# A change to a kernel

A Trainium2 kernel in raw Bass. Each change is traced through the code before it is run; then its result is given, and at the end why.

## The inputs

From the reference program:

~~~python
D_MODEL = 1024
BATCH = 1
SEQ = 1024
DEPTH = 2
DEC_BATCH = 8
DEC_SEQ = 4
PAST_LEN = 8192
PAGE_SIZE = 128
N_EVEN = (DEPTH + 1) // 2
N_ODD = DEPTH // 2
H_A = 4
DK_A = 128
DV_A = 128
CONV_W = 4
CHUNK_A = 64
G_B = 4
DG_B = 128
CHUNK_B = 128
H_C = 4
DK_C = 128
DV_C = 256
CHUNK_C = 64
D_FF = 4 * D_MODEL
EPS = 1e-6
QK_A = H_A * DK_A
V_A = H_A * DV_A
CONV_CH = 2 * QK_A + V_A
W_B = G_B * DG_B
D_IN_EVEN = CONV_CH + V_A + 2 * H_A + 2 * W_B
D_MIX_EVEN = V_A + W_B
QK_C = H_C * DK_C
V_C = H_C * DV_C
D_IN_ODD = 2 * QK_C + V_C + 2 * H_C + V_C
kernel_name = 'hybrid_gdn_sgu_mlstm_step'
~~~

The reference program's inputs, by name, type and shape:

~~~text
x_prompt: float32 [1, 1024, 1024]
x_sample: float32 [8, 4, 1024]
state_gdn: float32 [1, 8, 4, 128, 128]
state_gdn_conv: float32 [1, 8, 3, 1536]
state_mlstm_c: float32 [1, 8, 4, 128, 256]
state_mlstm_n: float32 [1, 8, 4, 128]
state_mlstm_m: float32 [1, 8, 4]
norm_g: float32 [2, 4, 1024]
w_in_even: float32 [1, 1024, 3080]
conv_w: float32 [1, 4, 1536]
a_log: float32 [1, 4]
dt_bias: float32 [1, 4]
gdn_norm_g: float32 [1, 128]
sgu_norm_g: float32 [1, 4, 128]
sgu_w: float32 [1, 4, 128, 128]
sgu_b: float32 [1, 4, 128]
w_out_even: float32 [1, 1024, 1024]
w_in_odd: float32 [1, 1024, 3080]
gate_b_odd: float32 [1, 8]
mlstm_norm_g: float32 [1, 256]
w_out_odd: float32 [1, 1024, 1024]
w_ff1: float32 [2, 1024, 4096]
w_ff2: float32 [2, 4096, 1024]
~~~

## The kernel

This version passes the check below. Parts that the changes do not touch are left out, as marked.

~~~python
from contextlib import ExitStack
import concourse.bass as bass
from concourse import mybir
F32 = mybir.dt.float32
F32R = mybir.dt.float32r
ALU = mybir.AluOpType
ACT = mybir.ActivationFunctionType
P = 128
D = 1024
KT = D // P
NP = 1024
NB, LS = 8, 4
NS = NB * LS
T = NP + NS
TILES = NP // P
H = 4
DFF = 4 * D
CONVW = 4
NCONV = 12
NCH = 24
# ... lines 21 to 25 left out
LEVELS = 7
LEVELS_S = 2
FG = 8
FK = 4
GN = (512, 512 + NS)
G0 = (0, 512)
PARTS = (((0, 512),), ((0, 272), (272, 272)))
PIECES = (4, 4)
# ... lines 34 to 41 stand in the diff
         ("post", 0, 1, 3, "A"), ("pre", 1, 1, 0, "A"), ("post", 1, 0, 1, "B"), ("pre", 1, 0, 2, "B"),
         ("post", 1, 1, 1, "B"), ("pre", 1, 1, 2, "B"), ("post", 1, 0, 3, "A"), ("post", 1, 1, 3, "B")]
PRE = [e for e, n in enumerate(NORMS) if n[0] == "pre"]
POST = [e for e, n in enumerate(NORMS) if n[0] == "post"]
# ... lines 46 to 55 left out
class Plan:
    def __init__(self):
        self.units, self.order, self.jobs = [], [], {}
        self.schedule()
        self.count()
    def unit(self, kind, l, g, a, k=0):
        u = len(self.units)
        self.units.append((kind, l, g, a, k))
        rows = [[("d", u, p)] for p in range(PIECES[g])]
# ... lines 65 to 72 left out
    def linear(self, kind, l, g, seq=None, gate=None):
        rows = []
        for i, c in enumerate(seq or range(NCH if kind == "in" else KT)):
            rows += self.unit(kind, l, g, c)
            if i == gate:
                rows[-1].append(("gate", l, g))
        return rows
    def ff(self, l, g, f0=0, f1=FG):
        rows = []
        for f in range(f0, f1):
            for k in range(FK):
                rows += self.unit("f1", l, g, f, k)
            for k in range(FK):
                rows += self.unit("f2", l, g, f, k)
        return rows
    def mix(self, rows, side):
        done = 0
        for i, row in enumerate(rows):
            self.order += row
            upto = (i + 1) * len(side) // len(rows)
            self.order += side[done:upto]
            done = upto
        self.order += side[done:]
    def norm(self, e, squares=True):
        kind = NORMS[e][0]
        out = [("sq", e, c) for c in range(KT)] if squares and e > 1 else []
        out += [("rx", e)] * (e < 2) + [("on", e)]
        nxt = e + 1 if kind == "post" and e < 14 else None
        for c in range(KT):
            out.append(("ap" if kind == "post" else "pr", e, c))
            if nxt is not None and c:
                out.append(("sq", nxt, c - 1))
        if nxt is not None:
            out.append(("sq", nxt, KT - 1))
            out += self.norm(nxt, False)
        return out
# ... lines 109 to 144 left out
    def ml(tiles):
        out = []
        for t in tiles:
            out += [("mx", t), ("rest",), ("rest",)]
            if t < TILES:
                out += [("m", t, s) for s in ("mA", "mB", "mC", "mD", "mE", "mF")]
            else:
                out += [("m", t, s) for s in ("mA", "mB", "mC")]
                for h in range(H):
                    out += [("ms", "num", h, 0), ("ms", "dc", h, 0), ("rest",), ("ms", "dc", h, 1), ("rest",)]
                out += [("ms", "end", 0, 0), ("rest",), ("rest",), ("m", t, "mF")]
        return out
    def schedule(self):
        add = self.order.extend
        rest = lambda n: [("rest",)] * n
# ... lines 160 to 171 stand in the diff
        side += [("gp", 1, 3)] + self.gdn(range(4, 8))[1:] + self.gdn_sample()
        rows = self.linear("out", 0, 0)
        for q in range(3):
            rows[8 * q + 7].append(("misc", f"tail{q}"))
        self.mix(rows, side[:22])
# ... lines 177 to 203 stand in the diff
                add([("yl", item[2])])
    def count(self):
        slot, last, rank = 0, {}, 0
        evac = {"act_evac": 0, "dve_evac": 0}
        begun, self.ends = set(), {}
        for item in self.order:
# ... lines 210 to 242 left out
            self.ends[item] = [(item[1], o) if item[0] == "d" else o for o in ended]
        self.in_rank, self.ff1_rank, self.after_conv = {}, {}, set()
# ... lines 245 to 251 stand in the diff
PLAN = Plan()
def build(nc, x_prompt, x_sample, state_gdn, state_gdn_conv, state_mlstm_c, state_mlstm_n, state_mlstm_m,
# ... lines 254 to 257 left out
    with ctx:
        sems = {}
        def S(name):
            if name not in sems:
                sems[name] = ctx.enter_context(nc.semaphore(name))
            return sems[name]
# ... lines 264 to 271 left out
        arena = sb("arena", [P, 12608])
# ... lines 273 to 276 left out
        hf2 = sb("hf2", [P, 2, GN[1]])
        xl = sb("xl", [P, 2, GN[1]])
        ident = sb("ident", [P, P])
# ... lines 280 to 291 left out
        par = sb("par", [P, P])
# ... lines 293 to 313 left out
        def carve(region, *shapes, at=0):
            out = []
            for shape in shapes:
                size = 1
                for s in shape:
                    size *= s
                v = region[:, at:at + size]
                if len(shape) > 1:
                    names = "abcd"[:len(shape)]
                    v = v.rearrange("p (" + " ".join(names) + ") -> p " + " ".join(names),
                                    **dict(zip(names, shape)))
                out.append(v)
                at += size
            assert at <= region.shape[1], at
            return out
        xc2, pout2, sgw_in, tails, csT, before3, tail_tm = carve(
            ffh, (2, XR), (2, GN[1]), (H, P), (NCONV, 27), (NCONV, 24), (NCONV, 3), (512,))
        def ACC(name, g):
            region = accA if name == "A" else arena
            return region[:, 0:KT * GN[g]].rearrange("p (k n) -> p k n", k=KT)
# ... lines 334 to 339 stand in the diff
            n = P if t < TILES else NS
            keys = ["X", "QH", "SQ", "RB", "DT", "QD", "XX", "RW", "KD", "RU", "VB"]
            shapes = [(NCH, n), (8, n), (8, n), (8, n), (H, n), (H, n), (2, 4, n)] + [(H, P)] * 4
# ... lines 343 to 368 left out
        def M4(i):
            return MB[:, i, :].rearrange("p (h n) -> p h n", h=4)
# ... lines 371 to 375 left out
        def tok(t):
            g = 0 if t < 4 else 1
            n = P if t < TILES else NS
            c0 = t * P - G0[g]
# ... lines 380 to 386 left out
        xd = [nc.dram_tensor(f"xd{g}", (KT, P, GN[g]), F32) for g in range(2)]
        w_in = [w_in_even, w_in_odd]
        w_out = [w_out_even, w_out_odd]
        spill_rank = {e: [x for x in PRE if NORMS[x][2] == NORMS[e][2]].index(e) + 1 for e in PRE}
        x_from = {e: max(x for x in PRE if x < e and NORMS[x][2] == NORMS[e][2]) for e in POST}
# ... lines 392 to 394 left out
        def mixed(name, v):
            return v + LEFT.get(name, 0)
        def evac_wait(eng, key):
            sem, v = PLAN.jobs[key]["read"]
            eng.wait_ge(S(sem), v)
        block = ctx.enter_context(nc.Block())
        @block.sync
        def _(sp):
            def x_load(t):
                if t >= 4:
                    sp.wait_ge(S("x_turned"), t - 3)
                    sp.wait_ge(S("x_squared"), t - 3)
# ... lines 407 to 410 left out
            sp.dma_start(x_tm[0:NS, 4, :], x_sample.rearrange("b s d -> (b s) d")).then_inc(S("x_loaded4"), 16)
            for u, (kind, l, g, a, k) in enumerate(PLAN.units):
# ... lines 413 to 416 left out
                else:
                    w = {"in": w_in[l][0], "out": w_out[l][0], "f1": w_ff1[l]}[kind] if kind != "f1" else w_ff1[l]
                    c0 = (a * FK + k) * P if kind == "f1" else a * P
# ... lines 420 to 422 left out
                if u >= 2:
                    sp.wait_ge(S("w_split"), u - 1)
                sp.dma_start(dst.rearrange("p (a b) -> p a b", a=src.shape[1]), src)\
                    .then_inc(S(f"w_loaded{u % 2}"), 16)
# ... lines 427 to 436 stand in the diff
                return pe.matmul(out, lhsT, rhs, start=start, stop=stop)
            def begin(key):
                for other in PLAN.jobs[key]["before"]:
                    evac_wait(pe, other)
# ... lines 441 to 444 left out
            def inputs_ready(kind, l, g, t):
                if kind == "in":
                    e = {(0, 0): 0, (0, 1): 1, (1, 0): 5, (1, 1): 9}[l, g]
                    pe.wait_ge(S("h_split"), KT * PRE.index(e) + t + 1)
                elif kind == "f1":
                    e = {(0, 0): 3, (0, 1): 7, (1, 0): 11, (1, 1): 13}[l, g]
                    pe.wait_ge(S("h_split"), KT * PRE.index(e) + t + 1)
                elif kind == "out" and t == 0:
                    pe.wait_ge(S("g_lo"), mixed("lo", GT[g][1]) if l else GT[g][1])
            def piece(u, p):
# ... lines 455 to 461 left out
                for i, (o, t) in enumerate(steps[p * per:(p + 1) * per]):
                    key = (u, o)
                    if o not in begun:
                        begun.add(o)
                        begin(key)
                    if kind == "f2" and k == 0 and o == 0:
                        first = PLAN.ff1_rank[u - FK]
                        pe.wait_ge(S("h1_split"), first + t + 1)
                    if a == 0 and k == 0 or kind != "f2" and a == 0 and k == 0:
                        inputs_ready(kind, l, g, t)
                    xh, xlow = (h1hi, h1lo) if kind == "f2" else (hhi[g], hlo[g])
                    bank = PLAN.jobs[key]["bank"]
                    end = max(b for a_, b in steps if a_ == o)
                    for n, (w, x) in enumerate(((whi, xh), (whi, xlow), (wlo, xh))):
                        for q, (c0, c1) in enumerate(PARTS[g]):
                            last = mm(DB[:, bank + q, 0:c1 - c0] if g == 0 else DB[:, bank + q, 0:272],
# ... lines 478 to 497 left out
            def misc(name):
# ... lines 499 to 536 left out
            def gate(l, g):
# ... lines 538 to 541 left out
                for i, t in enumerate(range(*GT[g])):
                    _, c, n = tok(t)
# ... lines 544 to 548 left out
            def gdn_prep(g, i):
                t0 = GT[g][0]
                if i == 1:
# ... lines 552 to 563 left out
                    if g:
                        smp = cols[0:NS, TILES, 5, :]
# ... lines 566 to 569 left out
                elif i == 2:
                    pe.wait_ge(S("gc_ready"), 2 * g + 1)
                    for j, t in enumerate(range(*GT[g])):
                        n = tok(t)[2]
                        b, c = (1, j * P) if t < TILES else (2, 0)
                        last = pe.transpose(MB[0:H, b, c:c + n], cols[0:n, t, 0, :], ident[0:n, 0:n])
                    last.then_inc(S("gc_rows"), 1)
            def gdn(t, step, q):
                m = gdn_map(t)
# ... lines 579 to 585 stand in the diff
                    w("sq")
                    if t in (0, 4):
# ... lines 588 to 632 left out
                elif step == "la":
                    for p in range(2):
                        w("inv", base + 2 * q - 1 + p)
# ... lines 636 to 650 stand in the diff
                    w("inv", base + 2 * lv)
                    for h in range(H):
                        last = mm(M4(3)[:, h, 0:n], m["RW"][0:n, h, :], m["XiT"](h))
# ... lines 654 to 717 left out
            def ml_prep(g, i):
# ... lines 719 to 726 left out
                elif i == 6:
                    pe.wait_ge(S("m_lw"), g + 1)
                    for j, t in enumerate(range(*GT[g])):
                        _, c, n = tok(t)
# ... lines 731 to 739 left out
            def ml(t, step):
# ... lines 741 to 829 left out
            def y_last(c):
                x = ACC("B", 1)
                pe.wait_ge(S("x_new"), KT * POST.index(15) + c + 1)
                if c == 0:
                    pe.wait_ge(S("y_cpA"), 4)
                    pe.wait_ge(S("y_cpB"), 4)
                for t in range(4, TILES):
                    last = pe.transpose(y_bank(t - 4, c // 4)[:, c % 4, :], x[:, c, tok(t)[1]], ident[:, :])
                if c % 4 == 3:
                    last.then_inc(S("y_turned"), 1)
                if c == KT - 1:
                    for k in range(2):
                        pe.wait_ge(S("y_cpA"), 6)
                        pe.wait_ge(S("y_cpB"), 6)
                        for q in range(4):
                            last = pe.transpose(y_bank(k, 0)[0:NS, q, :], x[:, 4 * k + q, tok(TILES)[1]], ident[:, :])
                    last.then_inc(S("y_turned"), 1)
# ... lines 847 to 874 left out
        def _(act):
            steps_done, logs = [0], [True]
            def A_(out, in_, func, **how):
                if func in (ACT.Ln, ACT.Exp) and not logs[0]:
                    act.preload_act_table_set("natural_log_exp_and_others")
                    logs[0] = True
                elif func in (ACT.Silu, ACT.Gelu, ACT.Sigmoid):
                    logs[0] = False
                return act.activation(out, in_, func, **how)
# ... lines 884 to 889 left out
            def hi(u):
# ... lines 891 to 895 left out
                A_(whi[:, u % 2, :], wst[:, u % 2, :], ACT.Copy).then_inc(S("w_hi"), 1)
            def done(key):
                act.wait_ge(S("job_done"), PLAN.jobs[key]["done"])
            def in_end(u, l, g, c):
                i = PLAN.in_rank[u]
                b, n = i % 2, GN[g]
                if l == 0 and c < NCONV:
                    ci = g * NCONV + c
                    if ci >= 2:
                        act.wait_ge(S("conv_done"), ci - 1)
# ... lines 906 to 908 left out
                    row, bank = xc2[:, ci % 2], PLAN.jobs[u, 0]["bank"]
                    if c == 0:
                        evac_wait(act, ("misc", "par"))
# ... lines 912 to 920 left out
                else:
                    if l == 0:
                        func = (ACT.Silu if c < 16 else ACT.Gelu) if g == 0 else ACT.Copy
                    else:
                        func = ACT.Copy if c < 16 else ACT.Sigmoid
                    if i >= 2:
# ... lines 927 to 933 stand in the diff
            def unit_end(key):
                u = key[0]
                kind, l, g, a, k = PLAN.units[u]
                if kind == "in":
                    in_end(u, l, g, a)
                elif kind == "out":
                    name = OUT_ACC[l, g]
                    if a == 0:
                        if (l, g) == (0, 0):
                            act.wait_ge(S("spilled0"), 16 * spill_rank[0])
# ... lines 944 to 949 left out
                    A_(like(ACC(name, g)[:, a, :], g), out_of(key, g), ACT.Copy).then_inc(S("act_evac"), 1)
                elif kind == "f1":
# ... lines 952 to 962 left out
                    evac_wait(act, key)
# ... lines 964 to 983 left out
            def misc(name):
# ... lines 985 to 1078 left out
            def gdn(t, step, q):
# ... lines 1080 to 1122 left out
                elif step == "kT":
                    w("kT")
                    w("vT")
                    for h in range(H):
                        last = A_(m["RU"][0:n, h, :], M4(3)[0:n, h, :], ACT.Copy, scale=cols[0:n, t, 1, h:h + 1])
                    s(last, "ru")
                    for h in range(H):
# ... lines 1130 to 1135 stand in the diff
                elif step == "vn":
                    w("vnew")
                    s(A_(m["VN"], M4(1), ACT.Copy), "vns")
# ... lines 1139 to 1154 left out
            def gdn_sample(step, j):
# ... lines 1156 to 1160 left out
                elif step == "end":
                    act.wait_ge(S("g_ofb"), TILES + 1)
                    A_(hhi[1][:, 4:8, tok(TILES)[1]], m["X"][:, 16:20], ACT.Copy).then_inc(S("g_hib"), 1)
                    out_squares(TILES)
            def ml_prep(g, i):
                if i == 0:
                    softplus("g_softplus", "z_ready", 2 + g)
                elif i == 1:
                    act.wait_ge(S(f"spilled{1 - g}"), 16 * spill_rank[(7, 11)[g]])
# ... lines 1170 to 1190 left out
            def ml(t, step):
                m = ml_map(t)
                g, c, n = tok(t)
                w = lambda name, v=t + 1: act.wait_ge(S("g_" + name), mixed(name, v))
                s = lambda ins, name: ins.then_inc(S("g_" + name), 1)
                if step == "mB":
                    w("bcW")
                    s(A_(m["E"], M4(3)[:, :, 0:n], ACT.Exp), "E")
                    w("dtu")
                    s(A_(m["WTm"][0:n], m["WTm"][0:n], ACT.Exp), "DTe")
                elif step == "mC":
                    w("vT")
                    for q in range(2):
                        last = A_(V1[0:n, 2 * q:2 * q + 2, 0:DV],
                                  MB[0:n, 1 + q, :].rearrange("p (h v) -> p h v", h=2), ACT.Copy)
                    s(last, "vb")
                elif step == "mD":
                    w("num")
                    for h in range(H):
                        A_(small[:, 1, h:h + 1], MB[:, h, DV:DV + 1], ACT.Abs)
                        last = A_(m["HN"][:, h], MB[:, h, 0:DV], ACT.Square, accum_out=small[:, 0, h:h + 1])
                    s(last, "oss")
                    head_rms(t, n)
                elif step == "mF":
                    w("ofa")
                    w("ofb")
                    s(A_(hhi[g][:, :, c], m["X"][:, 16:24], ACT.Copy), "hi")
# ... lines 1218 to 1221 left out
            def ml_sample(step, h, half):
                m = ml_map(TILES)
                if step == "num":
                    act.wait_ge(S("ms_num"), h + 1)
                    A_(m["HN"][0:NS, h], MB[0:NS, 0, 0:DV + 1], ACT.Copy).then_inc(S("ms_kept"), 1)
# ... lines 1227 to 1234 left out
            def y_out(t):
# ... lines 1236 to 1239 left out
                else:
                    act.wait_ge(S(f"cs_out{t % 2}"), 64)
                    act.wait_ge(S(f"cs_out{1 - t % 2}"), 64)
                A_(ystage[0:n, t % 2, 0:512], MB[0:n, 2 * (t % 2), :], ACT.Copy).then_inc(S("y_cpA"), 1)
            def y_last(c):
                if c % 4 < 3:
                    return
                half = c // 4
                act.wait_ge(S("y_turned"), 5 + half)
                for i in (0, 2):
                    if half == 0:
                        act.wait_ge(S(f"y_stored{i % 2}"), 32)
                    A_(ystage[:, i, half * 512:half * 512 + 512].rearrange("p (h n) -> p h n", h=4), y_bank(i, half),
                       ACT.Copy).then_inc(S("y_cpA"), 1)
                if half:
                    act.wait_ge(S("y_turned"), 7)
                    A_(ystage[0:NS, 4, 0:512].rearrange("p (h n) -> p h n", h=4), y_bank(0, 0)[0:NS], ACT.Copy)\
# ... lines 1257 to 1263 stand in the diff
                        hi(item[1] + 1)
                    for key in PLAN.ends[item]:
# ... lines 1266 to 1297 left out
        def _(dve):
            TT, STT = dve.tensor_tensor, dve.scalar_tensor_tensor
            steps_done = [0]
            def link(ins):
                steps_done[0] += 1
                ins.then_inc(S("dve_step"), 1)
                dve.wait_ge(S("dve_step"), steps_done[0])
# ... lines 1305 to 1308 left out
            def lo(u):
# ... lines 1310 to 1318 left out
            def h1_rest(u):
                f = PLAN.ff1_rank[u]
                _, l, g, a, k = PLAN.units[u]
                n = GN[g]
                r = relu2[:, f % 2, 0:n]
# ... lines 1324 to 1352 stand in the diff
                else:
                    dve.tensor_copy(tails[:, c, 0:3], row[:, 512:515])
                    dve.tensor_copy(tails[:, c, 3:27].rearrange("p (b s) -> p b s", s=3), smp[:, :, LS:LS + 3])\
                        .then_inc(S("conv_done"), 1)
            def unit_begin(u):
                kind, l, g, a, k = PLAN.units[u]
                if kind == "f1" and k or kind == "f2" and k == 0:
                    h1_rest(u - 1)
                lo(u + 1)
            def unit_end(key):
# ... lines 1363 to 1371 stand in the diff
                        if oc == 0:
                            e = {(0, 0): 3, (0, 1): 5, (1, 0): 9, (1, 1): 13}[l, g]
                            dve.wait_ge(S(f"spilled{NORMS[e][2]}"), 16 * spill_rank[e])
                        done(key)
                        dve.tensor_copy(v, out_of(key, g)).then_inc(S("dve_evac"), 1)
                    else:
                        done(key)
                        TT(v, out_of(key, g), v, ALU.add).then_inc(S("dve_evac"), 1)
# ... lines 1380 to 1383 left out
            def square(e, c):
# ... lines 1385 to 1387 left out
                if c == 0:
                    done(("on", e - 1))
                    ins = dve.tensor_copy(ssum[:, 0:n], sq2[:, 0, 0:n])
                else:
                    dve.wait_ge(S("squares_added"), r)
                    ins = TT(ssum[:, 0:n], ssum[:, 0:n], sq2[:, c % 2, 0:n], ALU.add)
                ins.then_inc(S("squares_added"), 1)
            def row_norm(e):
# ... lines 1396 to 1399 left out
                for t in range(*GT[e]):
                    _, c, n = tok(t)
                    last = dve.tensor_scalar(ssum[0:n, c], ident[0:n, 0:n], ssx[0:n, t:t + 1], None, ALU.mult)
                last.then_inc(S("diag"), 1)
            def apply(e, c):
                kind, l, g, q, name = NORMS[e]
                n = GN[g]
                r = POST.index(e)
                x = ACC(name, g)[:, c, :]
                if c == 0:
                    dve.wait_ge(S("rstd"), e - 1)
# ... lines 1411 to 1419 stand in the diff
                if c == 0:
                    if e < 2:
                        evac_wait(dve, ("on", e))
                    else:
                        dve.wait_ge(S("rstd"), e - 1)
                    if e == 0:
                        evac_wait(dve, ("misc", "par"))
                def rest(k):
                    dve.wait_ge(S("h_hi"), KT * PRE.index(e) + k + 1)
                    TT(hlo[g][:, k, :], hf2[:, k % 2, 0:n], hhi[g][:, k, :].bitcast(F32), ALU.subtract)\
                        .then_inc(S("h_split"), 1)
                if c >= 2:
                    dve.wait_ge(S("h_split"), KT * PRE.index(e) + c - 1)
# ... lines 1433 to 1438 left out
            def misc(name):
# ... lines 1440 to 1448 left out
            def gate(l, g):
                if g == 0:
                    dve.wait_ge(S("wg_hi_ready"), l + 1)
                    TT(wg_lo, wg[:, :, :], wg_hi.bitcast(F32), ALU.subtract).then_inc(S("wg_split"), 1)
# ... lines 1453 to 1496 left out
            def gdn(t, step, q):
# ... lines 1498 to 1500 left out
                lv = LEVELS if t < TILES else LEVELS_S
                base, basex = t * 2 * LEVELS, t * 2 * (LEVELS - 1)
# ... lines 1503 to 1510 left out
                elif step == "dec":
                    mp, mn = (maskpos, masknegT) if n == P else (maskposS, masknegTS)
# ... lines 1513 to 1538 left out
                elif step == "l0":
# ... lines 1540 to 1543 left out
                    for p in range(2):
                        w("t2s", base + 1 + p)
                        s(TT(m["XX"][0:n, p, 2:4], bcm(ident[0:n, 0:n], [n, 2, n]), m["T2"][0:n, 2 * p:2 * p + 2],
                             ALU.subtract), "inv")
                elif step == "la":
                    for p in range(2):
                        w("t2", base + 2 * q + 1 + p)
# ... lines 1551 to 1561 stand in the diff
                        TT(m["QDM"], m["QD"].unsqueeze(2).broadcast_to([P, H, NB, NS]),
                           colmask[:, :, :].unsqueeze(1).broadcast_to([P, H, NB, NS]), ALU.mult)\
# ... lines 1564 to 1615 left out
            def ml_prep(g, i):
# ... lines 1617 to 1665 left out
                elif i == 5:
                    dve.wait_ge(S("m_keep_in"), g + 1)
                    parts = [(tiles, 0, 4, [H, 4, P])] + ([(seqs, 4, 4 + NB, [H, NB, LS])] if g else [])
# ... lines 1669 to 1675 left out
            def ml(t, step):
# ... lines 1677 to 1730 left out
            def ml_sample(step, h, half):
                m = ml_map(TILES)
                n = NS
                if step == "dc":
# ... lines 1735 to 1741 left out
                    for b in range(4):
# ... lines 1743 to 1745 left out
                        STT(cs, cs, keepb[:, h, 4 + k:5 + k], MB[:, 1 + (4 * r + b) % 3, 0:DV + 1],
                            ALU.mult, ALU.add).then_inc(S("ms_upd"), 1)
# ... lines 1748 to 1753 left out
            def y_out(t):
# ... lines 1755 to 1761 left out
                dve.tensor_copy(ystage[0:n, t % 2, 512:1024], MB[0:n, 2 * (t % 2) + 1, :]).then_inc(S("y_cpB"), 1)
            def y_last(c):
                if c % 4 < 3:
                    return
                half = c // 4
                dve.wait_ge(S("y_turned"), 5 + half)
                for i in (1, 3):
                    if half == 0:
                        dve.wait_ge(S(f"y_stored{i % 2}"), 32)
                    dve.tensor_copy(ystage[:, i, half * 512:half * 512 + 512].rearrange("p (h n) -> p h n", h=4),
                                    y_bank(i, half)).then_inc(S("y_cpB"), 1)
                if half:
                    dve.wait_ge(S("y_turned"), 7)
                    dve.tensor_copy(ystage[0:NS, 4, 512:1024].rearrange("p (h n) -> p h n", h=4), y_bank(1, 0)[0:NS])\
                        .then_inc(S("y_cpB"), 1)
# ... lines 1777 to 1781 left out
            dve.memset(gtmp[:, :, :], 0.0)
            dve.memset(xc2[:, :, 0:3], 0.0)
# ... lines 1784 to 1794 stand in the diff
                    x_in(item[1])
                elif item[0] == "misc":
                    misc(item[1])
# ... lines 1798 to 1824 left out
        def _(pool):
            dma = pool.dma_start
# ... lines 1827 to 1830 left out
            def step(ins):
                steps_done[0] += 1
                ins.then_inc(S("const_step"), 1)
# ... lines 1834 to 1903 left out
            def send(u, l, g, c):
                i = PLAN.in_rank[u]
                n = GN[g]
                dma(proj[l][c, :, G0[g]:G0[g] + n], pout2[:, i % 2, 0:n]).then_inc(S(f"stored{i % 2}"), 16)
            def unit_end(key):
                u = key[0]
                kind, l, g, a, k = PLAN.units[u]
# ... lines 1911 to 1924 stand in the diff
                g = NORMS[e][2]
                r = POST.index(e)
                n = GN[g]
                if c == 0:
                    pool.wait_ge(S(f"spilled{g}"), 16 * spill_rank[x_from[e]])
# ... lines 1930 to 1940 stand in the diff
                        pool.wait_ge(S("x_cpB"), GT[g][1])
                    else:
                        pool.wait_ge(S("x_new"), KT * (POST.index(e - 1) + 1))
                    dma(xd[g][:, :, :].rearrange("k p n -> p k n"), ACC(name, g)).then_inc(S(f"spilled{g}"), 16)
            def gdn_x(t, late):
# ... lines 1946 to 1950 left out
                if late:
                    if t:
                        pool.wait_ge(S("g_lo"), t)
# ... lines 1954 to 1958 left out
                if t == 0:
                    pool.wait_ge(S("spilled1"), 16)
                    pool.wait_ge(S("h_split"), 2 * KT)
                    evac_wait(pool, ("misc", "csT"))
                    evac_wait(pool, ("misc", "par"))
                if t in (0, 4):
                    for b in range(2):
                        pool.wait_ge(S(f"stored{b}"), 16 * (len(SEQ_A) // 2, (NCH + len(SEQ_1)) // 2)[tok(t)[0]])
# ... lines 1967 to 1969 left out
                if t == TILES:
                    pool.wait_ge(S("g_lo"), t)
# ... lines 1972 to 2012 left out
            def cs_load(h):
                cs = ml_map(TILES)["CS"][:, h % 2]
                dma(cs[:, :, 0:DV], state_mlstm_c[0, :, h].rearrange("b k v -> k b v")).then_inc(S(f"ms_in{h % 2}"), 16)
# ... lines 2016 to 2018 left out
            def ml_x(t):
                g, c, n = tok(t)
                if t in (0, 4):
                    pool.wait_ge(S(f"spilled{1 - g}"), 16 * spill_rank[(7, 11)[g]])
# ... lines 2023 to 2026 left out
                if t:
                    pool.wait_ge(S("g_lo"), mixed("lo", t))
                dma(ml_map(t)["X"], proj[1][:, :, t * P:t * P + n].rearrange("c p t -> p c t")).then_inc(S("m_xin"), 16)
# ... lines 2030 to 2032 left out
            def ml(t, name):
                if t == TILES - 1 and name == "mF":
                    pool.wait_ge(S("g_state"), mixed("state", TILES + 1))
                    dma(c_p[0, 0].rearrange("h k v -> k h v"), CN[:, :, 0:DV]).then_inc(S("state_out"), 16)
                    with nc.allow_non_contiguous_dma("512 numbers"):
                        dma(n_p[0, 0].rearrange("h k -> k h").unsqueeze(2), CN[:, :, DV:DV + 1])\
                            .then_inc(S("state_out"), 16)
            def ml_sample(name, h, half):
                if name == "dc" and half:
                    cs = ml_map(TILES)["CS"][:, h % 2]
                    pool.wait_ge(S("ms_upd"), (h + 1) * NB)
                    dma(c_s[0, :, h].rearrange("b k v -> k b v"), cs[:, :, 0:DV]).then_inc(S(f"cs_out{h % 2}"), 16)
                    with nc.allow_non_contiguous_dma("1024 numbers"):
                        dma(n_s[0, :, h].rearrange("b k -> k b").unsqueeze(2), cs[:, :, DV:DV + 1])\
                            .then_inc(S(f"cs_out{h % 2}"), 16)
                    if h < 2:
                        pool.wait_ge(S(f"cs_out{h}"), 32)
                        cs_load(h + 2)
            def y_out(t):
                n = tok(t)[2]
                pool.wait_ge(S("y_cpA"), t + 1)
# ... lines 2054 to 2068 stand in the diff
                if item[0] == "d":
                    for key in PLAN.ends[item]:
                        unit_end(key)
                elif item[0] == "misc" and item[1].startswith("tail"):
                    q = int(item[1][-1])
                    evac_wait(pool, item)
                    dma(conv_p[0, 0][:, q * 512:(q + 1) * 512], tail_tm[0:3]).then_inc(S("tails_out"), 16)
                    dma(conv_s[0].rearrange("b j c -> (b j) c")[:, q * 512:(q + 1) * 512], tail_tm[3:27])\
                        .then_inc(S("tails_out"), 16)
# ... lines 2078 to 2085 stand in the diff
                    gdn_x(item[1], True)
                elif item[0] == "g":
# ... lines 2088 to 2096 left out
                elif item[0] == "m":
                    ml(*item[1:])
                elif item[0] == "ms":
# ... lines 2100 to 2107 stand in the diff
            for k in range(2):
                pool.wait_ge(S(f"gs_out{k}"), 32)
# ... lines 2110 to 2116 stand in the diff
_OUTS = [(1, 1024, 1024), (8, 4, 1024), (1, 1, 4, 128, 128), (1, 8, 4, 128, 128), (1, 1, 3, 1536), (1, 8, 3, 1536),
         (1, 8, 4, 512), (1, 1, 4, 128, 256), (1, 8, 4, 128, 256), (1, 1, 4, 128), (1, 8, 4, 128), (1, 1, 4),
         (1, 8, 4)]
def kernel(**inputs):
# ... lines 2121 to 2126 left out
    for name in _INS:
        a = _np.ascontiguousarray(inputs[name])
        arrays[f"in_{name}_dram"] = a
        args.append(nc.dram_tensor(f"in_{name}_dram", a.shape, _mybir.dt.from_np(a.dtype), kind="ExternalInput").ap())
    for i, shape in enumerate(_OUTS):
        args.append(nc.dram_tensor(f"out_{i}_dram", shape, _mybir.dt.float32, kind="ExternalOutput").ap())
# ... lines 2133 to 2135 left out
~~~

## The check

Each version is built for the chip and then run in the instruction-level simulator with its race detector on. The run must end, and the outputs must be finite and agree with the reference within bounds. A version can fail by a data race, a semaphore race, a deadlock, NaN or inf, wrong values, a read of memory that it has not written, or a refusal by the build. The simulator fills memory that was never written with NaN and refuses most reads of bytes that still belong to an earlier tile.

## Change 1, to the kernel above

~~~diff
--- before.py
+++ after.py
@@ -34,8 +34,9 @@
 GT = ((0, 4), (4, TILES + 1))
 SEQ_A = [0, 20, 1, 21, 2, 22, 3, 4, 5, 6, 7, 8, 9, 10, 11, 23]
 SEQ_B = list(range(12, 20))
-SEQ_1 = [c for i in range(8) for c in (i, (20, 21, 22, 23, 12, 13, 14, 15)[i])] + [8, 9, 10, 11]
+SEQ_1 = [0, 20, 1, 21, 2, 22, 3, 23, 4, 5, 12, 6, 7, 13, 8, 9, 14, 10, 11, 15]
 SEQ_2 = [16, 17, 18, 19]
+SEQ_3 = list(range(16, NCH)) + list(range(16))
 XR = 3 + 512 + NB * (3 + LS)
 NORMS = [("pre", 0, 0, 0, "A"), ("pre", 0, 1, 0, "B"), ("post", 0, 0, 1, "A"), ("pre", 0, 0, 2, "A"),
          ("post", 0, 0, 3, "A"), ("pre", 1, 0, 0, "A"), ("post", 0, 1, 1, "B"), ("pre", 0, 1, 2, "B"),
@@ -160,12 +161,12 @@
         add([("x", t) for t in range(4)] + [("misc", "par")])
         add(self.norm(0))
         side = [("x", t) for t in range(4, TILES + 1)] + [("misc", "csT")] + self.norm(1) + rest(3)
-        self.mix(self.linear("in", 0, 0, SEQ_A, 2), side)
+        self.mix(self.linear("in", 0, 0, SEQ_A, 10), side)
         side = [("gp", 0, 0), ("gx", 0), ("misc", "sgw")] + rest(1) + [("gp", 0, 1)] + rest(1) + [("gp", 0, 2)]
         side += rest(1) + [("gp", 0, 3)] + self.gdn(range(0, 4))[1:]
         late = side.index(("gx2", 0))
         self.mix(self.linear("in", 0, 0, SEQ_B), side[:late])
-        rows = self.linear("in", 0, 1, SEQ_1, 2)
+        rows = self.linear("in", 0, 1, SEQ_1, 8)
         self.mix(rows[:-3], side[late:])
         self.mix(rows[-3:], [])
         side = [("gp", 1, 0), ("gx", 4)] + rest(2) + [("gp", 1, 1)] + rest(1) + [("gp", 1, 2)] + rest(1)
@@ -177,27 +178,28 @@
         norm = self.norm(2, False)
         on2, on3 = norm.index(("on", 2)), norm.index(("on", 3))
         held, rows = self.linear("in", 0, 1, SEQ_2), self.ff(0, 0)
-        self.mix(held[:2], [])
-        self.mix(held[2:], norm[on2:on3 + 3])
+        self.mix(held[:4], [])
+        self.mix(held[4:], norm[on2:on3 + 3])
         for p in range(4):
             add(rows[p] + norm[on3 + 3 + 2 * p:on3 + 5 + 2 * p])
         self.mix(rows[4:-8], side[22:])
         self.mix(rows[-8:], [])
         self.mix(self.linear("out", 0, 1), rest(2) + self.norm(4, False))
-        self.mix(self.linear("in", 1, 0, None, 3), self.norm(6) + rest(20))
+        prep = lambda g: sum([[("mp", g, i), ("rest",)] for i in range(8)], [])
+        self.mix(self.linear("in", 1, 0, SEQ_3, 6), self.norm(6) + rest(2) + prep(0) + rest(2))
         rows = self.ff(0, 1)
-        self.mix(rows[:-12], sum([[("mp", 0, i), ("rest",)] for i in range(8)], []) + self.ml(range(0, 4)))
+        self.mix(rows[:-12], self.ml(range(0, 4)))
         self.mix(rows[-12:], [])
         self.mix(self.linear("out", 1, 0), rest(2) + self.norm(8, False))
-        self.mix(self.linear("in", 1, 1, None, 3), self.norm(10) + rest(20))
+        self.mix(self.linear("in", 1, 1, SEQ_3, 6), self.norm(10) + rest(2) + prep(1) + rest(2))
         rows = self.ff(1, 0, 0, 6)
-        self.mix(rows[:-6], sum([[("mp", 1, i), ("rest",)] for i in range(8)], []) + self.ml(range(4, TILES + 1)))
+        self.mix(rows[:-6], self.ml(range(4, TILES + 1)))
         self.mix(rows[-6:], [])
         self.mix(self.linear("out", 1, 1), [])
         rows = self.ff(1, 0, 6, 8)
         self.mix(rows[:48], rest(2) + self.norm(12, False))
         self.mix(rows[48:], [])
-        self.mix(self.ff(1, 1), rest(2) + self.norm(14, False) + [("y", t) for t in range(4)] + rest(20))
+        self.mix(self.ff(1, 1), rest(2) + self.norm(14, False) + [("xl",)] + [("y", t) for t in range(4)] + rest(20))
         for item in self.norm(15, False):
             add([item])
             if item[0] == "ap":
@@ -245,7 +247,7 @@
         for u, (kind, l, g, a, k) in enumerate(self.units):
             if kind == "in":
                 self.in_rank[u] = len(self.in_rank)
-                if u and self.units[u - 1][:3] == ("in", 0, 0) and self.units[u - 1][3] < NCONV:
+                if u and self.units[u - 1][:2] == ("in", 0) and self.units[u - 1][3] < NCONV:
                     self.after_conv.add(u)
             if kind == "f1":
                 self.ff1_rank[u] = len(self.ff1_rank)
@@ -334,6 +336,7 @@
         B_END = KT * GN[1]
         x_tm, rows_in, cs_tm = carve(arena, (5, D), (P,), (NCONV * P,), at=B_END)
         ystage = carve(arena, (5, D), at=B_END)[0]
+        xl_own = carve(arena, (5, GN[1]), at=B_END + 2 * D)[0]
         St, WT, GSG, GR, WTS, BROW, BROWS = carve(arena, (H, P), (H, P), (H, P), (GN[1],), (H, NS), (P,), (NS,),
                                                   at=10240)
         def gdn_map(t):
@@ -427,10 +430,17 @@
                 if u == 1:
                     for t in range(4, TILES):
                         x_load(t)
+            for half in range(2):
+                for j in range(2):
+                    for i, copied in ((2 * j, "y_cpA"), (2 * j + 1, "y_cpB")):
+                        sp.wait_ge(S(copied), 4 + 2 * half + j + 1)
+                        sp.dma_start(y_prompt[0, (4 + i) * P:(5 + i) * P, half * 512:half * 512 + 512],
+                                     ystage[:, i, half * 512:half * 512 + 512]).then_inc(S("y_last"), 16)
             sp.wait_ge(S("y_cpA"), 9)
             sp.wait_ge(S("y_cpB"), 9)
             sp.dma_start(y_sample.rearrange("b s d -> (b s) d"), ystage[0:NS, 4, :]).then_inc(S("y_last_s"), 16)
             sp.wait_ge(S("y_last_s"), 16)
+            sp.wait_ge(S("y_last"), 16 * 8)
         @block.tensor
         def _(pe):
             def mm(out, lhsT, rhs, start=True, stop=True):
@@ -579,7 +589,7 @@
                 g, c, n = tok(t)
                 X, QH = m["X"], m["QH"]
                 lv = LEVELS if t < TILES else LEVELS_S
-                base, basex = t * 2 * LEVELS, t * 2 * (LEVELS - 1)
+                base, basex, basei = t * 2 * LEVELS, t * 2 * (LEVELS - 1), t * 2 * (LEVELS - 2)
                 w = lambda name, v=t + 1: pe.wait_ge(S("g_" + name), v)
                 s = lambda ins, name: ins.then_inc(S("g_" + name), 1)
                 if step == "sum":
@@ -636,15 +646,19 @@
                         for h in (2 * p, 2 * p + 1):
                             last = mm(M4(3 * p)[0:n, h % 2, 0:n], m["A"][0:n, h, :], m["XiT"](h))
                         s(last, "t2")
+                        if q > 1:
+                            for h in (2 * p, 2 * p + 1):
+                                last = pe.transpose(M4(1 + p)[0:n, h % 2, 0:n], m["XiT"](h), ident[0:n, 0:n])
+                            s(last, "xt")
                 elif step == "lb":
                     if q == 1:
                         w("qk")
                         w("rhs")
                     for p in range(2):
                         w("t2s", base + 2 * q + 1 + p)
+                        if q > 1:
+                            w("xi", basei + 2 * q - 3 + p)
                         for h in (2 * p, 2 * p + 1):
-                            if q < lv - 1:
-                                mm(M4(1 + p)[0:n, h % 2, 0:n], m["T2"][0:n, h, :], m["Xi"](h))
                             last = mm(M4(1 + p)[0:n, 2 + h % 2, 0:n], m["Xi"](h), m["T2"][0:n, h, :])
                         s(last, "x")
                 elif step == "zw":
@@ -927,7 +941,7 @@
                         act.wait_ge(S(f"stored{b}"), 16 * (i // 2))
                     done((u, 0))
                     A_(like(pout2[:, b], g), out_of((u, 0), g), func).then_inc(S("act_evac"), 1)
-                if u in PLAN.after_conv:
+                if u in PLAN.after_conv and g == 0:
                     act.wait_ge(S("conv_y"), PLAN.units[u - 1][3] + 1)
                     y = pout2[:, (i - 1) % 2, 0:GN[0]]
                     A_(y, y, ACT.Silu).then_inc(S("conv_act"), 1)
@@ -1130,6 +1144,10 @@
                         A_(m["RW"][0:n, h, :], M4(2)[0:n, h, :], ACT.Copy, scale=cols[0:n, t, 2, h:h + 1])
                         last = A_(m["KD"][0:n, h, :], M4(2)[0:n, h, :], ACT.Copy, scale=cols[0:n, t, 3, h:h + 1])
                     s(last, "rhs")
+                elif step == "la" and q > 1:
+                    for p in range(2):
+                        w("xt", t * 2 * (LEVELS - 2) + 2 * q - 3 + p)
+                        s(A_(m["XX"][0:n, p, 0:2], M4(1 + p)[0:n, 0:2, 0:n], ACT.Copy), "xi")
                 elif step == "zw":
                     w("w")
                     s(A_(m["NW"], M4(3)[:, :, 0:n], ACT.Copy, scale=-1.0), "nw")
@@ -1257,7 +1275,7 @@
                         .then_inc(S("y_cpA"), 1)
             act.preload_act_table_set("natural_log_exp_and_others")
             for item in PLAN.order:
-                if item == ("misc", "par"):
+                if item == ("pr", 0, 0):
                     hi(0)
                 if item[0] == "d":
                     if item[2] == 0:
@@ -1324,29 +1342,32 @@
                 dve.wait_ge(S("h1_hi"), f + 1)
                 TT(h1lo[:, k, 0:n], r, h1hi[:, k, 0:n].bitcast(F32), ALU.subtract)\
                     .then_inc(S("h1_split"), 1)
-            def conv(u, g, c):
+            def conv(u, p):
+                _, _, g, c, _ = PLAN.units[u]
                 i = PLAN.in_rank[u]
-                b, n = i % 2, GN[g]
+                b = i % 2
                 ci = g * NCONV + c
                 row, y = xc2[:, ci % 2], pout2[:, b]
                 smp = row[:, 515:XR].rearrange("p (b s) -> p b s", b=NB)
-                ys = y[:, 512:544].rearrange("p (b s) -> p b s", b=NB)
-                cw = [par[:, 64 + j * NCONV + c:65 + j * NCONV + c] for j in range(CONVW)]
+                if p == 0:
+                    if g:
+                        dve.wait_ge(S("conv_done"), ci - 1)
+                        dve.tensor_copy(row[:, 0:3], before3[:, c, :])
+                        if c == 0:
+                            evac_wait(dve, ("misc", "csT"))
+                        link(dve.tensor_copy(smp[:, :, 0:3], csT[:, c, :].rearrange("p (b s) -> p b s", s=3)))
+                    return
+                j = p - 1
+                if j == 0:
+                    evac_wait(dve, (u, 0))
+                w = par[:, 64 + j * NCONV + c:65 + j * NCONV + c]
+                ins = STT(y[:, 0:512], row[:, j:j + 512], w, y[:, 0:512], ALU.mult, ALU.add)
                 if g:
-                    dve.wait_ge(S("conv_done"), ci - 1)
-                    dve.tensor_copy(row[:, 0:3], before3[:, c, :])
-                    if c == 0:
-                        evac_wait(dve, ("misc", "csT"))
-                    link(dve.tensor_copy(smp[:, :, 0:3], csT[:, c, :].rearrange("p (b s) -> p b s", s=3)))
-                evac_wait(dve, (u, 0))
-                for j in range(CONVW - 1):
-                    parts = [(y[:, 0:512], row[:, j:j + 512])]
-                    if g:
-                        parts.append((ys, smp[:, :, j:j + LS]))
-                    for o, x in parts:
-                        ins = STT(o, x, cw[j], o, ALU.mult, ALU.add)
-                    if j < CONVW - 2:
-                        link(ins)
+                    ys = y[:, 512:544].rearrange("p (b s) -> p b s", b=NB)
+                    ins = STT(ys, smp[:, :, j:j + LS], w, ys, ALU.mult, ALU.add)
+                if j < CONVW - 2:
+                    link(ins)
+                    return
                 ins.then_inc(S("conv_y"), 1)
                 if g == 0:
                     dve.tensor_copy(before3[:, c, :], row[:, 512:515]).then_inc(S("conv_done"), 1)
@@ -1363,9 +1384,7 @@
                 u, o = key
                 kind, l, g, a, k = PLAN.units[u]
                 n = GN[g]
-                if kind == "in" and l == 0 and a < NCONV:
-                    conv(u, g, a)
-                elif kind == "f2":
+                if kind == "f2":
                     oc = 2 * k + o
                     v = like(ACC(FF_ACC[l, g], g)[:, oc, :], g)
                     if a == 0:
@@ -1411,9 +1430,15 @@
                 if c >= 2:
                     dve.wait_ge(S("x_new"), KT * r + c - 1)
                 STT(hf2[:, c % 2, 0:n], x, gain(l, q, c), rstd[:, 0:n], ALU.mult, ALU.mult).then_inc(S("n_stt"), 1)
-                dve.wait_ge(S(f"xl{c % 2}"), 16 * (4 * r + c // 2 + 1))
+                if e < 15:
+                    dve.wait_ge(S(f"xl{c % 2}"), 16 * (4 * r + c // 2 + 1))
+                elif c == 0:
+                    dve.wait_ge(S("xl_own"), 16 * 5)
+                elif c >= 5:
+                    dve.wait_ge(S(f"xl{c % 2}"), 16 * (4 * r + c // 7 + 1))
+                old = xl_own[:, c, :] if e == 15 and c < 5 else xl[:, c % 2, 0:n]
                 dve.wait_ge(S("n_stt"), KT * e + c + 1)
-                TT(x, hf2[:, c % 2, 0:n], xl[:, c % 2, 0:n], ALU.add).then_inc(S("x_new"), 1)
+                TT(x, hf2[:, c % 2, 0:n], old, ALU.add).then_inc(S("x_new"), 1)
             def pre(e, c):
                 kind, l, g, q, name = NORMS[e]
                 n = GN[g]
@@ -1551,11 +1576,10 @@
                         s(TT(m["T2"][0:n, 2 * p:2 * p + 2], M4(3 * p)[0:n, 0:2, 0:n],
                              bcm(lmask[0:n, q, 0:n], [n, 2, n]), ALU.mult), "t2s")
                 elif step == "lb":
-                    c0 = 2 if q == lv - 1 else 0
                     for p in range(2):
                         w("x", basex + 2 * q - 1 + p)
-                        x = m["XX"][0:n, p, c0:4]
-                        s(TT(x, x, M4(1 + p)[0:n, c0:4, 0:n], ALU.subtract), "inv")
+                        x = m["XX"][0:n, p, 2:4]
+                        s(TT(x, x, M4(1 + p)[0:n, 2:4, 0:n], ALU.subtract), "inv")
                 elif step == "zw":
                     if n == NS:
                         w("qd")
@@ -1784,11 +1808,13 @@
             dve.memset(cols[:, :, :, :], 0.0).then_inc(S("cols_zero"), 1)
             dve.wait_ge(S("cols_zero"), 1)
             for item in PLAN.order:
-                if item == ("misc", "par"):
+                if item == ("pr", 0, 1):
                     lo(0)
                 if item[0] == "d":
                     if item[2] == 0:
                         unit_begin(item[1])
+                    if item[1] in PLAN.after_conv:
+                        conv(item[1] - 1, item[2])
                     for key in PLAN.ends[item]:
                         unit_end(key)
                 elif item[0] == "x":
@@ -1911,14 +1937,10 @@
                 if kind != "in":
                     return
                 if u in PLAN.after_conv:
-                    c = PLAN.units[u - 1][3]
-                    pool.wait_ge(S("conv_act"), c + 1)
-                    send(u - 1, 0, 0, c)
-                if l == 0 and a < NCONV:
-                    if g:
-                        pool.wait_ge(S("conv_y"), NCONV + a + 1)
-                        send(u, l, g, a)
-                else:
+                    _, _, g_, c, _ = PLAN.units[u - 1]
+                    pool.wait_ge(S("conv_y" if g_ else "conv_act"), g_ * NCONV + c + 1)
+                    send(u - 1, 0, g_, c)
+                if l or a >= NCONV:
                     evac_wait(pool, key)
                     send(u, l, g, a)
             def xl_load(e, c):
@@ -1930,11 +1952,25 @@
                 if KT * r + c >= 2:
                     pool.wait_ge(S("x_new"), KT * r + c - 1)
                 dma(xl[:, c % 2, 0:n], xd[g][c]).then_inc(S(f"xl{c % 2}"), 16)
+            def xl_last(chunks):
+                r = POST.index(15)
+                for c in chunks:
+                    if c == 0:
+                        pool.wait_ge(S("spilled1"), 16 * spill_rank[x_from[15]])
+                        pool.wait_ge(S("g_lo"), mixed("lo", TILES + 1))
+                        for b in range(2):
+                            pool.wait_ge(S(f"cs_out{b}"), 64)
+                    if c < 5:
+                        dma(xl_own[:, c, :], xd[1][c]).then_inc(S("xl_own"), 16)
+                    else:
+                        pool.wait_ge(S("x_new"), KT * r + (6 if c == 7 else 0))
+                        dma(xl[:, c % 2, 0:GN[1]], xd[1][c]).then_inc(S(f"xl{c % 2}"), 16)
             def norm_sum(e):
                 kind, l, g, q, name = NORMS[e]
                 if kind == "post":
-                    xl_load(e, 0)
-                    xl_load(e, 1)
+                    if e < 15:
+                        xl_load(e, 0)
+                        xl_load(e, 1)
                 else:
                     if e < 2:
                         pool.wait_ge(S("x_cpA"), GT[g][1])
@@ -2054,15 +2090,6 @@
                 pool.wait_ge(S("y_cpB"), t + 1)
                 dst = y_prompt[0, t * P:(t + 1) * P, :] if t < TILES else y_sample.rearrange("b s d -> (b s) d")
                 dma(dst, ystage[0:n, t % 2, :]).then_inc(S(f"y_stored{t % 2}"), 16)
-            def y_last(c):
-                if c % 4 < 3:
-                    return
-                half = c // 4
-                for j in range(2):
-                    for i, copied in ((2 * j, "y_cpA"), (2 * j + 1, "y_cpB")):
-                        pool.wait_ge(S(copied), 4 + 2 * half + j + 1)
-                        dma(y_prompt[0, (4 + i) * P:(5 + i) * P, half * 512:half * 512 + 512],
-                            ystage[:, i, half * 512:half * 512 + 512]).then_inc(S("y_last"), 16)
             start()
             constants()
             for item in PLAN.order:
@@ -2078,8 +2105,12 @@
                 elif item[0] == "on":
                     norm_sum(item[1])
                 elif item[0] == "ap":
-                    if item[2] < KT - 2:
+                    if item[1] < 15 and item[2] < KT - 2:
                         xl_load(item[1], item[2] + 2)
+                    if item == ("ap", 15, 5):
+                        xl_last((7,))
+                elif item[0] == "xl":
+                    xl_last(range(7))
                 elif item[0] == "gx":
                     gdn_x(item[1], False)
                 elif item[0] == "gx2":
@@ -2100,8 +2131,6 @@
                     ml_sample(*item[1:])
                 elif item[0] == "y":
                     y_out(item[1])
-                elif item[0] == "yl":
-                    y_last(item[1])
             pool.wait_ge(S("tails_out"), 32 * 3)
             pool.wait_ge(S("sguv_out"), 16)
             pool.wait_ge(S("state_out"), 16 * 5)
@@ -2110,7 +2139,6 @@
                 pool.wait_ge(S(f"cs_out{k}"), 64)
             pool.wait_ge(S("y_stored0"), 16 * 2)
             pool.wait_ge(S("y_stored1"), 16 * 2)
-            pool.wait_ge(S("y_last"), 16 * 8)
 _INS = ['x_prompt', 'x_sample', 'state_gdn', 'state_gdn_conv', 'state_mlstm_c', 'state_mlstm_n', 'state_mlstm_m',
         'norm_g', 'w_in_even', 'conv_w', 'a_log', 'dt_bias', 'gdn_norm_g', 'sgu_norm_g', 'sgu_w', 'sgu_b',
         'w_out_even', 'w_in_odd', 'gate_b_odd', 'mlstm_norm_g', 'w_out_odd', 'w_ff1', 'w_ff2']
~~~

### Trace

1. The hunks in the diff's order.
- Tables: SEQ_1 is reordered, SEQ_3 = 16..23 then 0..15 is new.
- Schedule: gates move to index 10, 8 and 6. `mp` items move into the layer-1 "in" phases, which now use SEQ_3. `held` splits at 4. `("xl",)` is added.
- `after_conv` now covers group 1.
- `xl_own` is carved in the arena.
- SP gets the eight y_prompt stores and the `y_last` wait.
- PE, ACT and DVE in gdn: Xi comes from a transpose (`xt`, `xi`) instead of a matmul and subtract.
- ACT: `conv_act` only for g == 0; `hi(0)` moves to `("pr",0,0)`, DVE's `lo(0)` to `("pr",0,1)`.
- DVE: conv is spread over the next unit's pieces; `apply` reads `xl_own` for e = 15.
- Pool: sends are deferred in both groups, `xl_last` is new, its `y_last` is removed.

2. Sequences. SEQ_1 holds 0..11, 12..15 and 20..23, which is 20 entries as before, so `(NCH + len(SEQ_1)) // 2` = 22 still matches in ranks 0..43. Convolution channels ascend, and the last one (11) is followed by 15, an "in" unit, so each has a successor in `after_conv`.

3. Conv in pieces. PIECES is 4: p = 0 writes history, p = 1, 2, 3 run j = 0, 1, 2. For ci = 12, p = 0 waits `conv_done` 11, then copies `before3` into row columns 0:3, disjoint from the new samples at 3 onward. p = 1 does `evac_wait(dve, (u, 0))`, and ACT's evacuation belongs to the preceding unit's last piece, so there is no cycle. For adjacent channels, ACT at ci waits `conv_done` ci - 1, met by conv ci - 2 inside unit ci - 1. Pool waits `conv_y` 12 + c + 1 at the successor's end, then sends. Counts close through group 1's last channel: `conv_y` 24.

4. Xi by transpose. Does `xt` count right? For t = 0, q = 2, p = 0, PE increments to 1 and ACT waits 2*2-3+0 = 1; at q = 6, p = 1 it is 10. The next tile's base is 2*(7-2) = 10, which agrees. The sample tile has two levels, so only q = 1 and no transposes. PE waits `inv` before the transpose, and DVE raised it after reading bank 1 + p, so the bank is free. ACT's read of that bank is closed by `w("xi", basei + 2 * q - 3 + p)` before PE writes it again. The old Xi readers finished before `x`, which `inv` follows. This part closes.

5. xl_own. B_END = 4352, so it spans 6400..9120. `ystage` slots 0 and 1, used by `y_out`, end at 6400. Slots 2 and 3 are 6400..8448 and are first written after `y_turned` 5, raised after x_new for c = 3, so chunks 0..3 are already read. Chunk 4 is 8576..9120, in slot 4, written only after `y_turned` 7. POST.index(15) = 7: c = 5 and 6 wait 16*29, c = 7 waits 16*30. The load of 7 waits x_new 62, after c = 5 was consumed. It closes; the old-tile readers of that region are partly in left-out lines, with `g_lo` and `cs_out` waits covering the printed ones.

6. SP stores. The `y_cpA`/`y_cpB` thresholds are 5, 6 then 7, 8, in the copies' order. The eight stores give 128, waited at the end. No later weight load is blocked, since they follow the loop.

7. mp placement. norm(6) gives 34 items, two rests, so `("mp",0,0)` is side item 36 of 54 over 96 rows; it comes after row 66. The gate is appended at row 27, ahead of it. `("on",7)`, which spills, is side item 25, ahead of mp's `spilled1` wait. No cycle.

8. SEQ_3 at the head of "in" (1,0). Which wait orders PE's reads of `hhi[0]`, `hlo[0]` after norm 5? The only printed one is `if a == 0 and k == 0 or kind != "f2" and a == 0 and k == 0: inputs_ready(kind, l, g, t)`. It waits `h_split` at KT * PRE.index(5) + t + 1. Here `a` is the unit's channel. Formerly the first unit had a = 0. Now the first unit has a = 16, then 17..23, so the call comes only at the ninth unit.

9. Could something else order it? The out(0,1) phase has 32 rows and a side of 2 + 26 = 28 items. Items 20..27 are `("pr",5,0)`..`("pr",5,7)`. At row 28, the first piece of the last out unit, 24 side items are done, that is pr 0..3. DVE's `unit_begin` there issues `lo(u + 1)`, the split of the first "in" unit's weights. That precedes pr 4..7, so `w_split` covers nothing of them. The bank wait in `begin` may reach at latest the last out unit's evacuation, which ACT does at row 31, after pr 0..6; `("pr",5,7)` follows on ACT and DVE. `rest(7)`, which writes hlo chunk 7, is later still.

10. The first "in" unit has eight t steps over four pieces, two each, so piece 3 multiplies chunks 6 and 7. Chunk 7 of `hhi[0]` is written by ACT and of `hlo[0]` by DVE with no PE wait between. The engines have separate instruction streams joined only by semaphores, as the Trainium skill's architecture overview states, so list order does not order them. Lines 455 to 461 of `piece` are left out; the printed call that serves t-by-t readiness is the guarded one. The second unit gets cover through `lo`, issued after pr 7 on DVE, but the first does not.

11. The same in "in" (1,1): norm(8) ends with pre 9 beside out(1,0), and SEQ_3 again starts at 16. `hhi[1]` chunk 7 is unordered there too. The gate at index 6 comes after six more units, so its wait comes too late in both groups.

12. `hi(0)` and `lo(0)`: ACT does `hi(0)` before handling pr(0,0), and DVE reaches `lo(0)` after its own pr(0,0). `hi(0)` needs only the weight load, so there is no cycle, and it precedes unit 0.

13. Weighing: the conv split, transpose route, xl_own and stores all close on printed waits. The reordered channel list strips the first layer-1 "in" unit of its wait on the normalised input. That leaves writes by ACT and DVE unordered with PE reads of the same SBUF bytes, on every schedule, which the race detector should report before any value is compared. Stale values would be the secondary effect. The forecast is a data race.

Verdict before the run: it fails with a data race (chance of passing: 12 in 100).

### Result

The version failed with a data race.

~~~text
RaceCondition: Single-core race (core 0)
READ(hlo0) without proper synchronization with prior op WRITE(hlo0) which is DVE instruction #1035, but this READ is only synchronized with DVE instructions through #1033.
Prior Instruction I-25008 : DVE TensorTensor wait:S[h_hi]>=28 out=[dt.float32r@hlo0_set+1536:[[4096, 128], [1, 512]]] in=[dt.float32@hf2_set+544:[[1088, 128], [1, 512]], dt.float32@hhi0_set+1536:[[4096, 128], [1, 512]]] op=AluOpType.subtract  update:S[h_split]++1
Current Instruction I-7111 :  PE Matmult out=[dt.float32@dense_set:[[2048, 128], [1, 512]]] in=[dt.float32r@hlo0_set+1536:[[4096, 128], [1, 512]], dt.float32r@whi_set+384:[[2048, 128], [1, 128]]] start_tensor_calc=False stop_tensor_calc=False tile_size=(128, 128) tile_position=(0, 0) 
~~~

## Trying a fix

Step 8 found this fault, with steps 9 to 11. The READ of `hlo0` at +1536 is chunk 3; its writer waits `h_hi` 28 = 8*3+3+1, norm 5. Channel 16 comes first, so the `a == 0` guard skips the `h_split` wait.

~~~diff
--- before.py
+++ after.py
@@ -478,5 +478,5 @@
                         first = PLAN.ff1_rank[u - FK]
                         pe.wait_ge(S("h1_split"), first + t + 1)
-                    if a == 0 and k == 0 or kind != "f2" and a == 0 and k == 0:
+                    if k == 0 and a == (SEQ_3[0] if kind == "in" and l else 0):
                         inputs_ready(kind, l, g, t)
                     xh, xlow = (h1hi, h1lo) if kind == "f2" else (hhi[g], hlo[g])
~~~

The first layer-1 "in" unit of each group now waits `h_split` chunk by chunk, and its successors follow in PE order. Layer 0 and the out and f1 units keep their guard at channel 0. The awaited norm items precede these units in every stream, so no cycle appears. A second fault may have been hidden, most plausibly in the earlier `mp` work or in `xl_own`, whose arena neighbours are partly left out; the printed waits make a pass likelier. Chance of passing: 77 in 100.

The patched version passed the check.

The run confirms that the new guard closes the reported race, in the simulator only; the patched version was not run on a chip. The patch cures the fault: PE waits for each input chunk before multiplying it, and every part of the change stays. It gives up only the unordered early start. "in" (1,1) takes the same guard, so no other printed place needs mending. For an f1 unit `a` is the feed-forward block, not a channel, so its guard stays at block 0.

## Why change 1 failed

The rule comes from the code, with the skill's overview behind it: engines run their own streams and are joined only by semaphores, so a wait that orders PE after the writes of an input chunk, here the one on `h_split`, must stand in PE's stream before its first read of that chunk. Before the change the guard did this, because layer-1 "in" began at channel 0. A chip would be harmed too: PE could multiply a stale hlo or hhi chunk (not run).

The trace in hindsight. The forecast before the first run was right. Steps 8 to 10 decided it, and what they conclude holds. Step 7 has a slip of one: with rows counted from 0, as in its gate at row 27, the first `mp` item comes after row 65 (66 * 54 // 96 = 37), not row 66, which changes nothing. Steps 9 and 10 argue from chunk 7, while the message names chunk 3: `rest` likely lags `pr` on DVE, so `lo(u + 1)` at row 28 likely covers only chunks 0 to 2. Step 9's "may reach at latest" about the bank wait was a guess, and step 10 leaned on the left-out start of `piece`; the result settles that neither covers chunk 3 for group 0. Step 11's second place, "in" (1,1), was not reported by the run. Step 13 says too much where it has `xl_own` close on printed waits: step 5 had left the old readers of that region partly to left-out lines. The pass of the patched version settles, in the simulator, the doubts left in steps 3 to 7 and 12.

To carry over. When a change reorders the units of a phase, look for waits guarded by a literal index such as `a == 0`, and check that the guard still names the unit issued first.
